# A change to a kernel

A Trainium2 kernel in raw Bass. Each change is traced through the code before it is run; then its result is given, and at the end why.

## The inputs

From the reference program:

~~~python
D_MODEL = 2048
BATCH = 1
SEQ = 256
DEPTH = 1
DEC_BATCH = 8
DEC_SEQ = 1
PAST_LEN = 2048
PAGE_SIZE = 128
A_HEADS = 12
A_HD = 64
A_W = A_HEADS * A_HD
BRANCHES = ((128, 1), (512, 4), (2048, 16))
MAX_WIN = max(w for w, _ in BRANCHES)
A_SCALE = A_HD ** -0.5
NUM_BUCKETS = 32
MAX_DISTANCE = MAX_WIN
POOL_WINDOWS = (2, 4, 8, 16)
POOL_G = len(POOL_WINDOWS)
POOL_W = D_MODEL - A_W
POOL_C = POOL_W // POOL_G
POOL_HIST = max(POOL_WINDOWS) - 1
IN_W = 3 * A_W + POOL_W
N_MEM = 256
X_HEADS = 4
X_HD = 128
X_W = X_HEADS * X_HD
X_SCALE = X_HD ** -0.5
N_GROUPS = 4
E_PER_GROUP = 8
N_EXPERTS = N_GROUPS * E_PER_GROUP
TOP_K = 2
D_EXPERT = 512
MOE_BLOCK = 128
EPS = 1e-6
kernel_name = "hymba_dilated_pool_hmoe_step"
~~~

The reference program's inputs, by name, type and shape:

~~~text
x_prompt: float32 [1, 256, 2048]
x_sample: float32 [8, 1, 2048]
cache_win_k: float32 [1, 8, 2048, 12, 64]
cache_win_v: float32 [1, 8, 2048, 12, 64]
state_pool: float32 [1, 8, 15, 1280]
cache_mem_k: float32 [1, 8, 256, 4, 128]
cache_mem_v: float32 [1, 8, 256, 4, 128]
mem_prompt: float32 [1, 256, 2048]
rel_bias: float32 [32, 12]
norm_mix_g: float32 [1, 2048]
w_in: float32 [1, 2048, 3584]
q_norm_g: float32 [1, 64]
k_norm_g: float32 [1, 64]
pool_w: float32 [1, 4, 320, 320]
pool_scale: float32 [1, 1280]
w_out: float32 [1, 2048, 2048]
norm_cross_g: float32 [1, 2048]
norm_mem_g: float32 [1, 2048]
w_cq: float32 [1, 2048, 512]
w_ck: float32 [1, 2048, 512]
w_cv: float32 [1, 2048, 512]
cq_norm_g: float32 [1, 128]
ck_norm_g: float32 [1, 128]
w_co: float32 [1, 512, 2048]
norm_ffn_g: float32 [1, 2048]
w_rg: float32 [1, 2048, 4]
b_rg: float32 [1, 4]
w_re: float32 [1, 2048, 32]
b_re: float32 [1, 32]
w_e_gate: float32 [1, 32, 2048, 512]
w_e_up: float32 [1, 32, 2048, 512]
w_e_down: float32 [1, 32, 512, 2048]
~~~

## The kernel

This version passes the check below. Parts that the changes do not touch are left out, as marked.

~~~python
from contextlib import ExitStack
import math
import numpy as np
import concourse.bass as bass
from concourse import mybir
F32 = mybir.dt.float32
I32 = mybir.dt.int32
U32 = mybir.dt.uint32
ALU = mybir.AluOpType
ACT = mybir.ActivationFunctionType
AX = mybir.AxisListType
P = 128
D = 2048
KT = D // P
SEQ = 256
PT = SEQ // P
NB = 8
TOK = SEQ + NB
TC = SEQ + 32
# ... lines 20 to 27 left out
WB = 2048
NM = 256
XH, XD = 4, 128
XW = XH * XD
NG, EG = 4, 8
NE = NG * EG
# ... lines 34 to 36 left out
BLK = 32
# ... lines 38 to 40 left out
BRANCHES = ((128, 1), (512, 4), (2048, 16))
# ... lines 42 to 47 left out
def bias_columns(dist):
    dist = np.asarray(dist)
    out = np.zeros((NBUCKET + 1, len(dist)), np.float32)
    for c, d in enumerate(dist):
        mult = sum(1 for w, s in BRANCHES if 0 <= d <= w and d % s == 0)
# ... lines 53 to 58 left out
DEC_ROWS = (P, 97, 96)
DEC_OFF = (0, P, P + 97)
NDEC = sum(DEC_ROWS)
# ... lines 62 to 107 left out
def hybrid_decoder_layer(nc, a):
    with ExitStack() as ctx:
# ... lines 110 to 114 left out
        xs_dram = nc.dram_tensor("moe_in", (NBLK * BLK, D), F32, kind="Internal").ap()
        ys_dram = nc.dram_tensor("moe_out", (NBLK * BLK, D), F32, kind="Internal").ap()
        ring = sb("ring", [P, 3, 8192])
        x3 = sb("x3", [P, 3, D])
        hT = sb("hT", [P, KT, TC])
# ... lines 120 to 134 left out
        st = sb("st", [P, 152])
# ... lines 136 to 140 left out
        hmT = slot2[:, 0:KT * NM].rearrange("p (k t) -> p k t", k=KT)
# ... lines 142 to 145 left out
        qkt_flat = qkT[:].rearrange("p a h t -> p (a h t)")
        rb = psm[:, 0, 0:H]
        rbs = psm[:, 0, 16:144].rearrange("p (i h) -> p i h", i=4)
# ... lines 149 to 154 left out
        zf = z[:].rearrange("p t n -> p (t n)")
        CK, CV, IN0 = 0, 1, 2
        POOLW = IN0 + NCH
        WOUT = POOLW + 1
        CQ, CO = WOUT + 4, WOUT + 5
# ... lines 160 to 175 left out
        memr = zf[:, 0:2 * D].rearrange("p (t n) -> p t n", t=2)
# ... lines 177 to 179 left out
        xq = zf[:, 0:3 * XW].rearrange("p (t n) -> p t n", t=3)
        xqT = zf[:, 1536:1536 + XH * SEQ].rearrange("p (h t) -> p h t", h=XH)
        xsq = zf[:, 2560:2560 + XW]
        oT = slot2[:, 0:XH * TC].rearrange("p (h t) -> p h t", h=XH)
        xprb = slot2[:, 1152:2176].rearrange("p (b j) -> p b j", b=2)
        xprT = slot2[:, 2176:3200].rearrange("p (b j) -> p b j", b=2)
        xkv = [zf[:, lo:lo + 2 * XW].rearrange("p (t n) -> p t n", t=2) for lo in (3072, 4096, 5120, 7168, 8192)]
# ... lines 187 to 189 left out
        xn = zf[:, 0:3 * D].rearrange("p (t n) -> p t n", t=3)
        M0 = 3 * D
        ffn_dump = zf[:, M0 + 900:M0 + 900 + D]
# ... lines 193 to 203 left out
        const_landed, x_landed = sem("const_landed"), sem("x_landed")
        w_landed = [sem("w_landed0"), sem("w_landed1")]
        v_filled, v_freed = sem("v_filled"), sem("v_freed")
        a_filled, a_freed = sem("a_filled"), sem("a_freed")
        dve_seq = sem("dve_seq")
        squared, mean_ready, root_ready, diag_ready = sem("squared"), sem("mean_ready"), sem("root_ready"), sem("diag_ready")
        zeros_ready, pads_ready = sem("zeros_ready"), sem("pads_ready")
# ... lines 211 to 213 left out
        keys_stored, rows_stored, stored = sem("keys_stored"), sem("rows_stored"), sem("stored")
# ... lines 215 to 220 left out
        keys_used, vals_used = sem("keys_used"), sem("vals_used")
# ... lines 222 to 225 left out
        xn_ready, exp_in, exp_out = sem("xn_ready"), sem("exp_in"), sem("exp_out")
# ... lines 227 to 243 left out
        def piece_landed(eng, i):
            n = i // 2 + 1
            if i % 2 == POOLW % 2 and i >= POOLW:
                n += POOL_DMAS - 1
            eng.wait_ge(w_landed[i % 2], 16 * n)
# ... lines 249 to 257 left out
        V_PRE = V_MK + 1 + 12
        QUERIES = {4: (0, 1, 2), 5: (3, 4, 5), 6: (6, 7)}
        V_QUERY = {4: 2 * 2, 5: 2 * 5, 6: 2 * 8}
# ... lines 261 to 267 stand in the diff
                eng.wait_ge(v_filled, V_MK + i)
            elif i < POOLW:
                n = i - IN0
                eng.wait_ge(v_filled, V_PRE + n + 1 + (FLIPS if n > 1 else 0) + V_QUERY.get(n, 0))
            elif i == POOLW:
                eng.wait_ge(a_filled, A_DEC - 1)
            elif i < CQ:
                eng.wait_ge(v_filled, V_WOUT - 12 + 3 * (i - WOUT + 1))
            else:
                eng.wait_ge(v_filled, {CQ: V_CQ, CO: V_CO}[i])
# ... lines 278 to 281 left out
        def xkv_ready(eng, j):
            eng.wait_ge(xkv_landed[j % XKVB], 16 * (j // XKVB + 1))
# ... lines 284 to 287 left out
        def _(sp):
            def big(i):
                if i >= 2:
                    piece_used(sp, i - 2)
                done = w_landed[i % 2]
                if IN0 <= i < POOLW:
                    n = i - IN0
                    src = a["w_in"][0][:, 512 * n:512 * n + 512].rearrange("(p k) n -> p k n", k=KT)
                elif i == POOLW:
                    g2 = a["pool_w"][0]
                    for c in range(2):
                        sp.dma_start(pw[:, 0:8, :].rearrange("p (g c) d -> p g c d", c=2)[:, :, c],
                                     g2[:, c * P:c * P + P, :].rearrange("g p d -> p g d")).then_inc(done, 16)
                    for o in range(2):
                        sp.dma_start(pw[64 * o:64 * o + 64, 8:10, :],
                                     g2[o:PG:2, 2 * P:PC, :].rearrange("g p d -> p g d")).then_inc(done, 16)
                    return
                elif WOUT <= i < CQ:
                    n = i - WOUT
                    src = a["w_out"][0][:, 512 * n:512 * n + 512].rearrange("(k p) n -> p k n", p=P)
                elif i < CO:
                    w = {CK: "w_ck", CV: "w_cv", CQ: "w_cq"}[i]
                    src = a[w][0].rearrange("(p k) n -> p k n", k=KT)
                else:
                    src = a["w_co"][0].rearrange("(k p) n -> p k n", p=P)
                    sp.dma_start(ring[:, i % 2, :].rearrange("p (k n) -> p k n", k=XH), src).then_inc(done, 16)
# ... lines 314 to 330 stand in the diff
                sp.dma_start(gqk[:, i, :], a[g].to_broadcast([P, HD])).then_inc(const_landed, 16)
            for i, g in enumerate(("cq_norm_g", "ck_norm_g")):
# ... lines 333 to 338 stand in the diff
            sp.wait_ge(brow_stored, 16)
            sp.dma_start(hankel.rearrange("p (h j) -> p h j", h=H),
                         bass.AP(tensor=bias_dram.tensor, offset=0, ap=[[1, P], [384, H], [1, SEQ]]))\
                .then_inc(bias_landed, 16)
            big(IN0)
# ... lines 344 to 346 left out
            for i in range(IN0 + 1, IN0 + 6):
                big(i)
            sp.wait_ge(qk_normed, 3)
            for dst, src in ((a["win_k_prompt"][0, 0].rearrange("(t p) h e -> p t (h e)", p=P), z[:, 0:2, AW:2 * AW]),
                             (a["win_k_sample"][0, :, WB - 1].rearrange("b h e -> b (h e)"), z[0:NB, 2, AW:2 * AW])):
                sp.dma_start(dst, src).then_inc(keys_stored, 16)
            for i in range(IN0 + 6, POOLW + 1):
                big(i)
            piece_used(sp, POOLW - 2)
            sp.dma_start(state[0:NB * HIST, :], a["state_pool"][0].rearrange("b s n -> (b s) n")).then_inc(state_landed, 16)
            sp.wait_ge(a_freed, A_MEM + 2 * NCH)
            sp.wait_ge(v_freed, V_IN)
            for dst, src in ((a["win_v_prompt"][0, 0].rearrange("(t p) h e -> p t (h e)", p=P), z[:, 0:2, 2 * AW:3 * AW]),
                             (a["win_v_sample"][0, :, WB - 1].rearrange("b h e -> b (h e)"), z[0:NB, 2, 2 * AW:3 * AW]),
                             (a["pool_prompt"][0, 0], z[P - HIST:P, 1, 3 * AW:IN_W]),
                             (a["pool_sample"][0, :, HIST - 1], z[0:NB, 2, 3 * AW:IN_W])):
                sp.dma_start(dst, src).then_inc(rows_stored, 16)
# ... lines 364 to 369 stand in the diff
                    sp.wait_ge(mem_stored, 2 * 16)
                    sp.dma_start(mv, a["mem_v_prompt"][0, 0].rearrange("(t p) h e -> p t (h e)", p=P)).then_inc(mv_landed, 16)
                    for w, lo, n in (("w_rg", 0, NG), ("w_re", NG, NE)):
                        sp.dma_start(wr[:, :, lo:lo + n], a[w][0].rearrange("(p k) n -> p k n", k=KT)).then_inc(router_landed, 16)
                    for w, lo, n in (("b_rg", 0, NG), ("b_re", NG, NE)):
                        sp.dma_start(b36[lo:lo + n, :], a[w][0].rearrange("(n o) -> n o", o=1)).then_inc(router_landed, 16)
            def expert_weights(i, e):
                first = isinstance(i, int)
                for half in range(2):
                    if first:
# ... lines 380 to 382 left out
                    for m, w in enumerate(("w_e_gate", "w_e_up")):
                        src = a[w][0][e] if first else a[w][0][bass.ds(e, 1)].rearrange("o k n -> (o k) n")
                        sp.dma_start(ring[:, half, 4096 * m:4096 * m + 4096].rearrange("p (k n) -> p k n", k=8),
# ... lines 386 to 400 left out
            for t in range(3):
                sp.wait_ge(x_final, t + 1)
                if t < 2:
                    sp.dma_start(a["y_prompt"][0, t * P:(t + 1) * P, :], x3[:, t, :]).then_inc(stored, 16)
                else:
                    sp.dma_start(a["y_sample"][:, 0], x3[0:NB, 2, :]).then_inc(stored, 16)
            sp.wait_ge(stored, 3 * 16)
            sp.wait_ge(copied, (2 * NB + 1) * 16)
            sp.wait_ge(keys_stored, 2 * 16)
            sp.wait_ge(rows_stored, 4 * 16)
# ... lines 411 to 417 stand in the diff
            def cache_copy(i):
                b, kv = i // 2, i % 2
                src = a[("cache_win_k", "cache_win_v")[kv]][0, b, 1:WB].rearrange("s h e -> (s h e)")
                dst = a[("win_k_sample", "win_v_sample")[kv]][0, b, 0:WB - 1].rearrange("s h e -> (s h e)")
                pool.dma_start(dst.rearrange("(p f) -> p f", p=96), src.rearrange("(p f) -> p f", p=96)).then_inc(copied, 16)
# ... lines 423 to 441 left out
            pool.wait_ge(a_freed, A_MEM + 2 * NCH)
            for b in range(NB):
                if b == 2:
# ... lines 445 to 448 left out
                    pool.wait_ge(a_freed, A_ATT)
                if b >= 3:
                    pool.wait_ge(vals_used, b - 2)
                window_rows(1, b, vbuf[b % 3], val_landed[b % 3])
            pool.dma_start(a["pool_sample"][0, :, 0:HIST - 1], a["state_pool"][0, :, 1:HIST]).then_inc(copied, 16)
            pool.wait_ge(a_freed, A_DEC)
# ... lines 455 to 458 left out
            for j in range(2 * NB):
# ... lines 460 to 464 left out
                if j >= XKVB:
                    if j - XKVB < NB:
                        pool.wait_ge(keys_used, NB + j - XKVB + 1)
                    else:
                        pool.wait_ge(vals_used, j - XKVB + 1)
                c = a[("cache_mem_k", "cache_mem_v")[kv]][0, b].rearrange("(t p) h e -> p t (h e)", p=P)
                pool.dma_start(xkv[j % XKVB], c).then_inc(xkv_landed[j % XKVB], 16)
# ... lines 472 to 474 left out
            pool.wait_ge(xn_ready, 3)
            pool.wait_ge(slots_ready, 1)
            for s in range(2):
                for t in range(3):
                    n = P if t < 2 else NB
                    pool.indirect_dma_start(xs_dram[:, :], bass.IndirectOffsetOnAxis(ap=slot_i[0:n, s, t:t + 1], axis=0),
                                            xn[0:n, t, :], None).then_inc(scattered, 16)
            pool.wait_ge(scattered, 6 * 16)
            def block_rows(i):
                if not isinstance(i, int):
                    pool.wait_ge(xt_filled, i)
                rows = xs_dram[0:BLK] if isinstance(i, int) else xs_dram[bass.ds(i * BLK, BLK)]
                for c in range(4):
                    pool.dma_start(xe[32 * c:32 * c + 32, :], rows[:, 512 * c:512 * c + 512]).then_inc(xe_landed, 16)
# ... lines 489 to 510 left out
        def _(pe):
            nv = na = nd = 0
            mm = nc.tensor.matmul
            def vbank():
                nonlocal nv
                if nv >= 4:
                    pe.wait_ge(v_freed, nv - 3)
                nv += 1
                return VB[(nv - 1) % 4]
            def abank():
                nonlocal na
                if na >= 4:
                    pe.wait_ge(a_freed, na - 3)
                na += 1
                return AB[(na - 1) % 4]
# ... lines 526 to 536 stand in the diff
                        for k in range(4):
                            last = mm(bk[:, P * k:P * k + P], cols[:, 4 * j + k, :], dg[:, t, :], start=True, stop=True)
                        last.then_inc(v_filled, 1)
            def project(xT, w, nk, tile, bk, filled):
                for k in range(nk):
                    last = mm(bk[:, :], xT[:, k, tile * P:tile * P + P], w[:, k, :], start=(k == 0), stop=(k == nk - 1))
                last.then_inc(filled, 1)
            def project_sample(xT, w, nk, bk, filled):
                for k in range(nk):
                    for c in range(4):
                        last = mm(bk[32 * c:32 * c + 32, 0:P], xT[:, k, SEQ:TC], w[:, k, P * c:P * c + P],
# ... lines 548 to 566 stand in the diff
                for j in range(2):
                    for t in range(2):
                        last = nc.tensor.transpose(bk[:, P * (2 * j + t):P * (2 * j + t) + P],
# ... lines 570 to 572 left out
            def query_row(rows, lo, n, b):
                bk = vbank()
                mm(bk[:, 0:n], ident[0:NB, b:b + 1].to_broadcast([NB, P]), rows[0:NB, 2, lo:lo + n], start=True, stop=True)\
                    .then_inc(v_filled, 1)
            for n in range(NCH):
                i = IN0 + n
                queries = iter(QUERIES.get(n, ()))
                def next_query():
                    for b in queries:
                        query_row(z, 0, 512, b)
# ... lines 583 to 593 left out
                if n == 1:
                    pe.wait_ge(bias_landed, 16)
                    for f in range(FLIPS):
                        mm(vbank()[:, :], flip, hankel[:, 512 * f:512 * f + 512], start=True, stop=True)\
                            .then_inc(v_filled, 1)
            def turn_scores(tiles, offs, base):
                pe.wait_ge(keys_used, NB * (base + 1))
                for hf in range(2):
# ... lines 602 to 604 left out
                    last.then_inc(v_filled, 1)
            def turn_probs(tiles, offs, base):
                for hf in range(2):
                    pe.wait_ge(s_probs, 2 * base + hf + 1)
                    bk = abank()
                    for t, n in enumerate(tiles):
# ... lines 611 to 619 left out
                            last = nc.tensor.transpose(bk[:, P * (2 * j + t):P * (2 * j + t) + P],
                                                       z[:, t, s * AW + P * (pair + j):s * AW + P * (pair + j) + P], ident[:])
                    last.then_inc(a_filled, 1)
# ... lines 623 to 631 stand in the diff
                        turn(s - 1)
                    if s >= 2:
                        value(s - 2)
            probs_seen = 0
            turned = {}
            def score_win(h):
                r = slice(64 * (h % 2), 64 * (h % 2) + 64)
                bk = vbank()
                mm(bk[:, 0:P], qkT[r, 0, h // 2, 0:P], qkT[r, 1, h // 2, 0:P], start=True, stop=True)
                mm(bk[:, P:3 * P], qkT[r, 0, h // 2, P:SEQ], qkT[r, 1, h // 2, :], start=True, stop=True)\
                    .then_inc(v_filled, 1)
# ... lines 643 to 648 left out
            def value_win(h):
                pe.wait_ge(a_freed, turned[h])
# ... lines 651 to 685 left out
            def values_of(b, tiles, widths, buf, banks):
# ... lines 687 to 691 left out
                if i < 3:
                    last.then_inc(vals_used, 1)
                else:
                    last.then_inc(v_filled, len(banks))
            def own_heads(masked_rows, ktiles):
                pe.wait_ge(v_freed, nv)
                bk = abank()
                for k in range(ktiles):
                    last = mm(bk[:, 4 * k:4 * k + 4], masked_rows[:, P * k:P * k + P], sel[:], start=True, stop=True)
                    if k == 0:
                        last.then_inc(vals_used, 1)
# ... lines 703 to 709 left out
            pe.wait_ge(a_freed, A_ATT + 2)
            for b in range(NB):
# ... lines 712 to 718 left out
                if b == 3:
                    pe.wait_ge(a_freed, na)
# ... lines 721 to 726 left out
            all_emptied()
            for i in range(WOUT, WOUT + 4):
                piece_landed(pe, i)
# ... lines 730 to 736 stand in the diff
            project_sample(hT, wk(CQ), KT, abank(), a_filled)
            project(hT, wk(CQ), KT, 1, vbank(), v_filled)
            pe.wait_ge(xq_normed, 3)
            for pair in range(2):
                bk = abank()
                for j in range(2):
                    for t in range(2):
                        last = nc.tensor.transpose(bk[:, P * (2 * j + t):P * (2 * j + t) + P],
                                                   xq[:, t, P * (2 * pair + j):P * (2 * pair + j) + P], ident[:])
                last.then_inc(a_filled, 1)
            all_emptied()
            def score_mem(h):
                bk = vbank()
                for t in range(2):
                    last = mm(bk[:, NM * t:NM * t + NM], xqT[:, h, P * t:P * t + P], mkT[:, h, :], start=True, stop=True)
                last.then_inc(v_filled, 1)
            def turn_mem(h):
                bk = abank()
                for m in range(2):
                    for t in range(2):
                        last = nc.tensor.transpose(bk[:, SEQ * m + P * t:SEQ * m + P * t + P],
                                                   xprb[:, h % 2, NM * t + P * m:NM * t + P * m + P], ident[:])
                last.then_inc(a_filled, 1)
                turned[h] = na
            def value_mem(h):
                if h == 0:
                    pe.wait_ge(mv_landed, 16)
                pe.wait_ge(a_freed, turned[h])
                bk = abank()
                for m in range(2):
                    last = mm(bk[:, 0:SEQ], mv[:, m, XD * h:XD * h + XD], xprT[:, h % 2, SEQ * m:SEQ * m + SEQ],
# ... lines 768 to 776 stand in the diff
                if b % 4 == 0:
                    banks = [vbank()]
                xkv_ready(pe, NB + b)
                values_of(b, (P, P), ((0, XW),), xkv[(NB + b) % XKVB], banks)
# ... lines 781 to 794 stand in the diff
            for k in range(KT):
                last = mm(bk[0:36, 0:TOK], wr[:, k, :], hT[:, k, 0:TOK], start=(k == 0), stop=(k == KT - 1))
            last.then_inc(v_filled, 1)
            pe.wait_ge(v_freed, nv)
            bk = vbank()
# ... lines 800 to 802 left out
            last.then_inc(v_filled, 1)
            pe.wait_ge(pairs_ready, 1)
            bk = vbank()
            pairs, before = rt[:, 0:96], rt[:, 96:224]
            mm(bk[:, 0:128], ones, before, start=True, stop=False)
            mm(bk[:, 0:96], tri[:], pairs, start=False, stop=True).then_inc(v_filled, 1)
            pe.wait_ge(over_cols_ready, 1)
            bk = vbank()
            mm(bk[:, 0:NE], ones[0:NE, :], rt[0:NE, 224:256], start=True, stop=True).then_inc(v_filled, 1)
            all_emptied()
            def expert(i):
                first = isinstance(i, int)
# ... lines 815 to 854 left out
        def _(act):
            na = nroot = nsq = 0
            def filled():
                nonlocal na
                na += 1
                act.wait_ge(a_filled, na)
                return AB[(na - 1) % 4]
            def freed(ins):
                ins.then_inc(a_freed, 1)
            def norm_squares(rows, tiles, dump, col):
                nonlocal nroot, nsq
                for t in range(tiles):
                    if t:
                        act.wait_ge(squared, nsq)
                    nsq += 1
                    nc.scalar.activation(dump, rows[:, t, :], ACT.Square, accum_out=st[:, col + t:col + t + 1])\
                        .then_inc(squared, 1)
                roots(st[:, col + 3:col + 3 + tiles], st[:, col + 6:col + 6 + tiles])
            def roots(src, dst):
                nonlocal nroot
                nroot += 1
                act.wait_ge(mean_ready, nroot)
                nc.scalar.activation(dst, src, ACT.Sqrt).then_inc(root_ready, 1)
            def head_squares(rows, t, n, width, dump, heads):
                nonlocal nsq
                nsq += 1
                nc.scalar.activation(dump[0:n, 0:width], rows[0:n, t, 0:width], ACT.Square).then_inc(squared, 1)
# ... lines 882 to 888 left out
            act.wait_ge(x_landed, 32)
            act.wait_ge(squared, nsq)
            norm_squares(x3, 3, norm_dump, 0)
            freed(nc.scalar.copy(mk[:, 0, :], filled()[:, :]))
            act.wait_ge(a_freed, na)
            act.wait_ge(v_freed, V_MK)
# ... lines 895 to 901 left out
            for n in range(NCH):
                if n == 3:
                    act.wait_ge(a_freed, na)
                    act.wait_ge(v_freed, V_PRE + 3 + FLIPS)
# ... lines 906 to 916 left out
            def sample_exps(base, width):
                for hf in range(2):
                    act.wait_ge(s_biased, 2 * base + hf + 1)
                    nc.scalar.activation(psm[:, hf, 0:width], psm[:, hf, 0:width], ACT.Exp, bias=st[:, 112 + hf:113 + hf],
                                         accum_out=st[:, 114 + hf:115 + hf]).then_inc(s_exped, 1)
            sample_exps(0, NDEC)
            heads_done = 0
            def attend(nh, parts, probs, turn, value):
                nonlocal heads_done
                for s in range(nh + 2):
                    if s < nh:
# ... lines 928 to 930 left out
                        for j, (lo, hi) in enumerate(parts):
                            last = nc.scalar.activation(probs[:, s % 2, lo:hi], probs[:, s % 2, lo:hi], ACT.Exp,
                                                        bias=st[:, 96 + q + j:97 + q + j],
                                                        accum_out=st[:, 104 + q + j:105 + q + j])
# ... lines 935 to 948 left out
            def probs_back(tiles):
                for hf in range(2):
                    bk = filled()
                    for t, n in enumerate(tiles):
                        last = nc.scalar.copy(s_in[0:n, t, hf, :], bk[0:n, P * t:P * t + P])
                    freed(last)
            def sample_out(dst, kts, hf):
                bk = filled()
                freed(nc.scalar.copy(dst[:, 0:kts, SEQ + 4 * hf:SEQ + 4 * hf + 4],
# ... lines 958 to 961 left out
            for kt in range(10):
                pool_map(kt)
# ... lines 964 to 972 stand in the diff
            act.wait_ge(v_freed, V_CQ)
            for t in range(3):
                if t:
                    act.wait_ge(xq_normed, t)
                head_squares(xq, t, P if t < 2 else NB, XW, xsq, XH)
            act.wait_ge(xq_normed, 3)
            for pair in range(2):
# ... lines 980 to 991 stand in the diff
            nc.scalar.activation(rt[:, 1312:1315], rt[:, 1312:1315], ACT.Exp).then_inc(exp_out, 1)
            def expert(i):
                first = isinstance(i, int)
# ... lines 995 to 999 left out
                if not first:
# ... lines 1001 to 1003 left out
                rows = ys_dram[0:BLK] if first else ys_dram[bass.ds(i * BLK, BLK)]
                for c in range(4):
                    act.dma_start(rows[:, 512 * c:512 * c + 512], yo[32 * c:32 * c + 32, :]).then_inc(y_stored, 16)
# ... lines 1007 to 1014 left out
        def _(dve):
            nv = nseq = nroot = nsq = 0
            V = nc.vector
            def filled():
                nonlocal nv
                nv += 1
                dve.wait_ge(v_filled, nv)
                return VB[(nv - 1) % 4]
            def link(ins):
                nonlocal nseq
                nseq += 1
                ins.then_inc(dve_seq, 1)
                dve.wait_ge(dve_seq, nseq)
            def mean_root(sums, mean, root, inv, n):
                nonlocal nroot
                V.tensor_scalar(mean, sums, 1.0 / n, EPS, ALU.mult, ALU.add).then_inc(mean_ready, 1)
# ... lines 1031 to 1046 stand in the diff
                        V.tensor_tensor(dst[:, 4 * j:4 * j + 4, P * t:P * t + n], src,
                                        gT[:, gain, 4 * j:4 * j + 4].unsqueeze(2).to_broadcast([P, 4, n]), ALU.mult)\
                            .then_inc(v_freed, 1)
            def head_norm(rows, t, n, heads, width, squares, gain, done):
                nonlocal nsq
                nsq += 1
                dve.wait_ge(squared, nsq)
                sm, mean, root, inv = (st[0:n, c:c + heads] for c in (128, 32, 64, 128))
                link(V.tensor_reduce(sm, squares[0:n, 0:heads * width].rearrange("p (h e) -> p h e", h=heads), AX.X, ALU.add))
                mean_root(sm, mean, root, inv, width)
                r3 = rows[0:n, t, 0:heads * width].rearrange("p (h e) -> p h e", h=heads)
                link(V.tensor_tensor(r3, r3, inv.unsqueeze(2).to_broadcast([n, heads, width]), ALU.mult))
                gs = [gain[0:n, g, :].unsqueeze(1) for g in (range(2) if heads == 2 * H else done[1])]
# ... lines 1060 to 1064 left out
            def sample_scores(buf, b, tiles, widths, heads_of, width):
                hf, i = b // 4, b % 4
                rows = buf[b % len(buf)]
                for (lo, n) in widths:
                    src = rows[:, :, lo:lo + n]
                    V.tensor_tensor(src, src, filled()[:, 0:n].unsqueeze(1).to_broadcast([P, tiles, n]), ALU.mult)\
                        .then_inc(v_freed, 1)
                dve.wait_ge(v_freed, nv)
                V.tensor_reduce(s_in[:, 0:tiles, hf, 32 * i:32 * i + heads_of],
                                rows.rearrange("p t (h e) -> p t h e", e=width), AX.X, ALU.add).then_inc(keys_used, 1)
            def sample_softmax(base, width, scale, rows):
                for hf in range(2):
                    bk = filled()
                    if rows is not None:
                        V.scalar_tensor_tensor(out=psm[:, hf, 0:width], in0=bk[:, 0:width], scalar=scale, in1=rows,
                                               op0=ALU.mult, op1=ALU.add).then_inc(v_freed, 1)
                    else:
                        V.tensor_scalar(psm[:, hf, 0:width], bk[:, 0:width], scale, None, ALU.mult).then_inc(v_freed, 1)
# ... lines 1083 to 1094 stand in the diff
            link(V.memset(rbs[32:33].rearrange("p i h -> p (i h)"), 1.0))
            dve.nop().then_inc(zeros_ready, 1)
# ... lines 1097 to 1105 stand in the diff
            for t in range(2):
                head_norm(mk, t, P, XH, XD, msq, gxx, (mk_normed, (1,)))
            V.tensor_copy(mv[:, 1, :], filled()[:, :]).then_inc(v_freed, 1)
# ... lines 1109 to 1115 stand in the diff
            V.memset(kbuf[1][96:P, 1:3], 0.0).then_inc(pads_ready, 1)
            for i in range(NCH):
                queries = iter(QUERIES.get(i, ()))
                def next_scores():
                    for b in queries:
                        key_ready(dve, b)
                        sample_scores(kbuf, b, 3, ((0, 512), (512, 256)), H, HD)
# ... lines 1123 to 1127 left out
                V.tensor_copy(z[:, 1, 512 * i:512 * i + 512], filled()[:, :]).then_inc(v_freed, 1)
                next_scores()
                for n in range(FLIPS if i == 1 else 0):
                    V.tensor_copy(bias_flat[:, 512 * n:512 * n + 512], filled()[:, :]).then_inc(v_freed, 1)
                if i == 2:
                    dve.wait_ge(v_freed, nv)
                    dve.wait_ge(a_freed, A_MEM + 2 * 3)
                    for t in range(3):
                        head_norm(z, t, P if t < 2 else NB, 2 * H, HD, sq, gqk, (qk_normed, None))
            assert nv == V_IN
# ... lines 1138 to 1143 stand in the diff
                for s in range(nh + 1):
                    if s < nh:
                        bk = filled()
                        if s >= 2:
                            dve.wait_ge(a_freed, a_before + turn_job(s - 2) + 1)
                        enter(s, bk)
                        dve.wait_ge(v_freed, nv)
                        q = 4 * (s % 2)
                        for j, (lo, hi) in enumerate(parts):
                            last = V.tensor_reduce(st[:, 116 + j:117 + j], probs[:, s % 2, lo:hi], AX.X, ALU.max)
                        link(last)
                        V.tensor_scalar(st[:, 96 + q:98 + q], st[:, 116:118], -1.0, None, ALU.mult).then_inc(biased, 1)
                    if s >= 1:
# ... lines 1157 to 1163 left out
                        for j, (lo, hi) in enumerate(parts):
                            last = V.tensor_scalar(probs[:, h % 2, lo:hi], probs[:, h % 2, lo:hi], st[:, 118 + j:119 + j],
                                                   None, ALU.mult)
                        last.then_inc(probs_ready, 1)
            def enter_win(h, bk):
                V.scalar_tensor_tensor(out=prb[:, h % 2, 0:P], in0=bk[:, 0:P], scalar=HD ** -0.5, in1=bias[:, h, P:SEQ],
                                       op0=ALU.mult, op1=ALU.add)
                V.scalar_tensor_tensor(out=prb[:, h % 2, P:3 * P], in0=bk[:, P:3 * P], scalar=HD ** -0.5, in1=bias[:, h, :],
                                       op0=ALU.mult, op1=ALU.add).then_inc(v_freed, 1)
            dve.wait_ge(keys_stored, 2 * 16)
            dve.wait_ge(a_freed, A_QKT)
            attend(H, ((0, P), (P, 3 * P)), prb, enter_win, A_QKT)
            def sample_mask(widths, out, m, a_before):
                for hf in range(2):
                    if hf:
                        dve.wait_ge(a_freed, a_before + 1)
                    for j, (lo, n) in enumerate(widths):
                        last = V.tensor_tensor(out[:, lo:lo + n], filled()[:, 0:n], m[:, lo:lo + n], ALU.mult)
# ... lines 1182 to 1203 stand in the diff
            for t in range(3):
                head_norm(xq, t, P if t < 2 else NB, XH, XD, xsq, gxx, (xq_normed, (0,)))
# ... lines 1206 to 1227 stand in the diff
            L36 = R(260, 36)
            pen, le, eq, c1, oh1, oh2 = R(370, 4), R(384, NE), R(480, NE), R(576, NE), R(672, NE), R(768, NE)
            lg2, ohg, m1, m2, cm = R(1300, 4), R(864, 4), R(880, 1), R(884, 1), R(888, 1)
# ... lines 1231 to 1233 left out
            base = moec[:, NE:2 * NE].unsqueeze(1).to_broadcast([P, 3, NE])
# ... lines 1235 to 1242 left out
            dve.nop().then_inc(v_freed, 1)
# ... lines 1244 to 1275 left out
            TT(before[:, 3 * NE:4 * NE], before[:, 2 * NE:3 * NE], pairs[:, 2, :], ALU.add).then_inc(pairs_ready, 1)
# ... lines 1277 to 1289 left out
            V.tensor_scalar(rt[0:NE, 224:256], tri[0:NE, 0:NE], cm[0:NE, 0, :], None, ALU.mult).then_inc(over_cols_ready, 1)
# ... lines 1291 to 1310 left out
            dve.nop().then_inc(v_freed, 2)
            dve.nop().then_inc(slots_ready, 1)
            def expert(i):
                first = isinstance(i, int)
# ... lines 1315 to 1317 left out
                V.tensor_tensor(XT.rearrange("p j (c s) -> p j c s", c=4), pb[0][:, :].rearrange("p (j c s) -> p j c s", j=4, c=4),
                                gT[:, 3, :].rearrange("p (c j) -> p j c", j=4).unsqueeze(3).to_broadcast([P, 4, 4, 32]),
                                ALU.mult).then_inc(xt_ready, 1)
                dve.wait_ge(gate_exp, i + 1)
                V.tensor_scalar(gd, ge, 1.0, None, ALU.add).then_inc(hid_seq, 1)
# ... lines 1323 to 1325 left out
                V.tensor_tensor(gd, pb[1][:, 0:P], gr, ALU.mult).then_inc(hid_seq, 1)
                dve.wait_ge(hid_seq, 3 * i + 3)
                V.tensor_tensor(hid, pb[1][:, P:2 * P], gd, ALU.mult).then_inc(hid_ready, 1)
# ... lines 1329 to 1369 left out
~~~

## The check

Each version is built for the chip and then run in the instruction-level simulator with its race detector on. The run must end, and the outputs must be finite and agree with the reference within bounds. A version can fail by a data race, a semaphore race, a deadlock, NaN or inf, wrong values, a read of memory that it has not written, or a refusal by the build. The simulator fills memory that was never written with NaN and refuses most reads of bytes that still belong to an earlier tile.

## Change 1, to the kernel above

~~~diff
--- before.py
+++ after.py
@@ -261,7 +261,9 @@
         V_IN = V_PRE + NCH + FLIPS + 2 * NB
         V_WOUT = V_IN + 2 + H + 4 + 12
         V_CQ = V_WOUT + 12 + 1
-        V_CO = V_CQ + XH + NB + 2 + 2 + 12
+        V_XP = V_CQ + XH
+        V_XR = V_XP + 8 + NB + 2 + 8
+        V_CO = V_XR + 2 + 4
         N_CONST = 22
         def piece_used(eng, i):
             if i < IN0:
@@ -314,17 +316,14 @@
                     return
                 sp.dma_start(wk(i), src).then_inc(done, 16)
             sp.dma_start(memr, a["mem_prompt"][0].rearrange("(t p) n -> p t n", p=P)).then_inc(mem_landed, 16)
-            sp.dma_start(x3[:, 0:2, :], a["x_prompt"][0].rearrange("(t p) n -> p t n", p=P)).then_inc(x_landed, 16)
-            sp.wait_ge(zeros_ready, 1)
-            sp.dma_start(x3[0:NB, 2, :], a["x_sample"][:, 0]).then_inc(x_landed, 16)
             for dst, src in ((ident[:], cc("ident")), (rb[0:NBUCKET], a["rel_bias"]),
                              (ohp[0:33], cc("ohp", 33)), (ohs[0:33], cc("ohs", 33)),
                              (tri[:], cc("tri")), (flip, cc("flip")), (moec[:], cc("moe")),
                              (poolsc[:].rearrange("p a g b -> p (a g b)"), cc("pools")), (sel[:], cc("sel"))):
                 sp.dma_start(dst, src).then_inc(const_landed, 16)
+            sp.wait_ge(zeros_ready, 1)
             for i in range(4):
                 sp.dma_start(rbs[0:NBUCKET, i, 0:H], a["rel_bias"]).then_inc(const_landed, 16)
-            big(0)
             for i, g in enumerate(("norm_mix_g", "norm_mem_g", "norm_cross_g", "norm_ffn_g")):
                 sp.dma_start(gT[:, i, :], a[g][0].rearrange("(p k) -> p k", k=KT)).then_inc(const_landed, 16)
             for i, g in enumerate(("q_norm_g", "k_norm_g")):
@@ -333,6 +332,7 @@
                 sp.dma_start(gxx[:, i, :], a[g].to_broadcast([P, XD])).then_inc(const_landed, 16)
             with nc.allow_non_contiguous_dma(reason="1280 scale values, one per partition"):
                 sp.dma_start(psc[:], a["pool_scale"][0].rearrange("(k p) -> p k", p=P)).then_inc(const_landed, 16)
+            big(0)
             big(1)
             sp.wait_ge(v_freed, 2)
             sp.dma_start(bias_dram[:, :], brow[0:H, :]).then_inc(brow_stored, 16)
@@ -364,6 +364,7 @@
             sp.wait_ge(keys_stored, 2 * 16)
             sp.wait_ge(a_freed, A_QKT)
             sp.dma_start(poolc, cc("pool")).then_inc(poolc_landed, 16)
+            sp.wait_ge(rows_stored, 4 * 16)
             for i in range(WOUT, CO + 1):
                 big(i)
                 if i == WOUT + 2:
@@ -411,7 +412,7 @@
             sp.wait_ge(mem_stored, 2 * 16)
         @block.gpsimd
         def _(pool):
-            pool.wait_ge(zeros_ready, 2)
+            pool.wait_ge(zeros_ready, 3)
             piece_used(pool, CK)
             pool.dma_start(xs_dram.rearrange("(p r) n -> p (r n)", p=P).rearrange("p (r n) -> p r n", n=512),
                            zero_row.unsqueeze(1).to_broadcast([P, NBLK * BLK // P * D // 512, 512])).then_inc(xs_zeroed, 16)
@@ -526,11 +527,11 @@
             def all_emptied():
                 pe.wait_ge(v_freed, nv)
                 pe.wait_ge(a_freed, na)
-            def norm_turn(rows, tiles):
+            def norm_turn(rows, first, end):
                 nonlocal nd
                 nd += 1
                 pe.wait_ge(diag_ready, nd)
-                for t in range(tiles):
+                for t in range(first, end):
                     cols = rows[:, t, :].rearrange("p (m k) -> p k m", k=KT)
                     for j in range(4):
                         bk = vbank()
@@ -548,19 +549,19 @@
                                   start=(k == 0), stop=(k == nk - 1))
                 last.then_inc(filled, 1)
             pe.wait_ge(const_landed, 16 * N_CONST)
-            pe.wait_ge(zeros_ready, 2)
+            pe.wait_ge(zeros_ready, 3)
             bk = vbank()
             mm(bk[0:H, 0:384], rb[0:33], ohp[0:33, :], start=True, stop=True).then_inc(v_filled, 1)
             bk = vbank()
             mm(bk[:, 0:NDEC], rbs[0:33].rearrange("p i h -> p (i h)"), ohs[0:33, :], start=True, stop=True)\
                 .then_inc(v_filled, 1)
-            norm_turn(memr, 2)
+            norm_turn(memr, 0, 2)
             all_emptied()
             for i in (CK, CV):
                 piece_landed(pe, i)
                 project(hmT, wk(i), KT, 0, abank(), a_filled)
                 project(hmT, wk(i), KT, 1, vbank(), v_filled)
-            norm_turn(x3, 3)
+            norm_turn(x3, 0, 3)
             pe.wait_ge(mk_normed, 2)
             for pair in range(2):
                 bk = abank()
@@ -623,9 +624,10 @@
             all_emptied()
             def attend(nh, score, turn, value):
                 nonlocal probs_seen
+                score(0)
                 for s in range(nh + 2):
-                    if s < nh:
-                        score(s)
+                    if s + 1 < nh:
+                        score(s + 1)
                     if 1 <= s <= nh:
                         probs_seen += 1
                         pe.wait_ge(probs_ready, probs_seen)
@@ -730,7 +732,7 @@
                 project(mixT, wk(i), KT, 0, vbank(), v_filled)
                 project(mixT, wk(i), KT, 1, vbank(), v_filled)
                 project_sample(mixT, wk(i), KT, vbank(), v_filled)
-            norm_turn(x3, 3)
+            norm_turn(x3, 0, 3)
             all_emptied()
             piece_landed(pe, CQ)
             project(hT, wk(CQ), KT, 0, abank(), a_filled)
@@ -768,9 +770,15 @@
                               start=(m == 0), stop=(m == 1))
                 last.then_inc(a_filled, 1)
             attend(XH, score_mem, turn_mem, value_mem)
-            for b in range(NB):
-                query_row(xq, 0, XW, b)
+            pe.wait_ge(a_freed, na)
+            piece_landed(pe, CO)
+            wo = ring[:, CO % 2, :].rearrange("p (k n) -> p k n", k=XH)
+            for n in range(4):
+                for t in range(2):
+                    project(oT, wo[:, :, 512 * n:512 * n + 512], XH, t, vbank(), v_filled)
+                    query_row(xq, 0, XW, 2 * n + t)
             turn_scores((P, P), (0, P), 1)
+            norm_turn(x3, 0, 2)
             turn_probs((P, P), (0, P), 1)
             pe.wait_ge(a_freed, na)
             for b in range(NB):
@@ -781,14 +789,9 @@
                 if b % 4 == 3:
                     own_heads(xmasked, XH)
             all_emptied()
-            piece_landed(pe, CO)
-            wo = ring[:, CO % 2, :].rearrange("p (k n) -> p k n", k=XH)
             for n in range(4):
-                w = wo[:, :, 512 * n:512 * n + 512]
-                project(oT, w, XH, 0, vbank(), v_filled)
-                project(oT, w, XH, 1, vbank(), v_filled)
-                project_sample(oT, w, XH, vbank(), v_filled)
-            norm_turn(x3, 3)
+                project_sample(oT, wo[:, :, 512 * n:512 * n + 512], XH, vbank(), v_filled)
+            norm_turn(x3, 2, 3)
             all_emptied()
             pe.wait_ge(router_landed, 4 * 16)
             bk = vbank()
@@ -964,9 +967,17 @@
                 if kt == 1:
                     sample_out(mixT, H // 2, 0)
             sample_out(mixT, H // 2, 1)
-            act.wait_ge(v_freed, V_WOUT)
-            norm_squares(x3, 3, zf[:, 0:D], 0)
-            act.wait_ge(squared, nsq)
+            def chunk_squares(n, tiles):
+                nonlocal nsq
+                act.wait_ge(squared, nsq)
+                for t in tiles:
+                    nsq += 1
+                    nc.scalar.activation(qkt_flat[:, 512 * t:512 * t + 512], x3[:, t, 512 * n:512 * n + 512], ACT.Square,
+                                         accum_out=st[:, 12 + 4 * t + n:13 + 4 * t + n]).then_inc(squared, 1)
+            for n in range(4):
+                act.wait_ge(v_freed, V_WOUT - 12 + 3 * (n + 1))
+                chunk_squares(n, range(3))
+            roots(st[:, 3:6], st[:, 6:9])
             freed(nc.scalar.copy(xq[:, 0, :], filled()[:, :]))
             sample_rows(xq, filled(), 0)
             act.wait_ge(a_freed, na)
@@ -980,12 +991,18 @@
                 freed(nc.scalar.copy(xqT[:, 2 * pair:2 * pair + 2, :].rearrange("p j t -> p (j t)"), filled()[:, :]))
             attend(XH, ((0, NM), (NM, 2 * NM)), xprb, lambda h: freed(nc.scalar.copy(xprT[:, h % 2, :], filled()[:, :])),
                    lambda h: freed(nc.scalar.copy(oT[:, h, 0:SEQ], filled()[:, 0:SEQ])))
+            for n in range(4):
+                act.wait_ge(v_freed, V_XP + 4 * n + 3)
+                chunk_squares(n, range(2))
             sample_exps(1, NM)
+            roots(st[:, 3:5], st[:, 6:8])
             probs_back((P, P))
             for hf in range(2):
                 sample_out(oT, XH, hf)
-            act.wait_ge(v_freed, V_CO)
-            norm_squares(x3, 3, ffn_dump, 0)
+            for n in range(4):
+                act.wait_ge(v_freed, V_XR + 2 + n + 1)
+                chunk_squares(n, range(2, 3))
+            roots(st[:, 5:6], st[:, 8:9])
             act.wait_ge(exp_in, 1)
             nc.scalar.activation(rt[:, 1300:1312], rt[:, 1300:1312], ACT.Exp).then_inc(exp_out, 1)
             act.wait_ge(exp_in, 2)
@@ -1031,16 +1048,19 @@
                 nroot += 1
                 dve.wait_ge(root_ready, nroot)
                 link(V.reciprocal(inv, root))
-            def norm_scales(tiles, col=0):
+            def norm_scales(first, end, col=0, chunks=1):
                 nonlocal nsq
-                nsq += tiles
+                nsq += (end - first) * chunks
                 dve.wait_ge(squared, nsq)
-                mean_root(*(st[:, col + c:col + c + tiles] for c in (0, 3, 6, 9)), D)
-                for t in range(tiles):
+                if chunks > 1:
+                    link(V.tensor_reduce(st[:, first:end], st[:, 12 + 4 * first:12 + 4 * end].rearrange("p (t n) -> p t n", n=4),
+                                         AX.X, ALU.add))
+                mean_root(*(st[:, col + c + first:col + c + end] for c in (0, 3, 6, 9)), D)
+                for t in range(first, end):
                     last = V.tensor_scalar(dg[:, t, :], ident[:], st[:, col + 9 + t:col + 10 + t], None, ALU.mult)
                 last.then_inc(diag_ready, 1)
-            def norm_rows(tiles, gain, dst):
-                for t in range(tiles):
+            def norm_rows(first, end, gain, dst):
+                for t in range(first, end):
                     for j in range(4):
                         n = P if t < 2 else 32
                         src = filled()[:, :].rearrange("p (k m) -> p k m", k=4)[:, :, 0:n]
@@ -1083,12 +1103,13 @@
                     dve.wait_ge(v_freed, nv)
                     link(V.tensor_reduce(st[:, 120:121], psm[:, hf, 0:width], AX.X, ALU.max))
                     V.tensor_scalar(st[:, 112 + hf:113 + hf], st[:, 120:121], -1.0, None, ALU.mult).then_inc(s_biased, 1)
+            def sample_probs(base, width):
                 for hf in range(2):
                     dve.wait_ge(s_exped, 2 * base + hf + 1)
                     link(V.reciprocal(st[:, 122 + hf:123 + hf], st[:, 114 + hf:115 + hf]))
                     V.tensor_scalar(psm[:, hf, 0:width], psm[:, hf, 0:width], st[:, 122 + hf:123 + hf], None, ALU.mult)\
                         .then_inc(s_probs, 1)
-            V.memset(rbs[0:32].rearrange("p i h -> p (i h)"), 0.0)
+            V.memset(rbs[0:32].rearrange("p i h -> p (i h)"), 0.0).then_inc(zeros_ready, 1)
             V.memset(x3[:, 2, :], 0.0).then_inc(zeros_ready, 1)
             V.memset(s_in[:].rearrange("p a b c -> p (a b c)"), 0.0)
             V.memset(rb[32:33], 1.0)
@@ -1097,9 +1118,9 @@
             dve.wait_ge(const_landed, 16 * N_CONST)
             V.tensor_copy(brow[0:H, :], filled()[0:H, 0:384]).then_inc(v_freed, 1)
             V.tensor_copy(biasS, filled()[:, 0:NDEC]).then_inc(v_freed, 1)
-            norm_scales(2, 12)
-            norm_rows(2, 1, hmT)
-            norm_scales(3)
+            norm_scales(0, 2, 12)
+            norm_rows(0, 2, 1, hmT)
+            norm_scales(0, 3)
             V.tensor_copy(mk[:, 1, :], filled()[:, :]).then_inc(v_freed, 1)
             assert nv == V_MK
             dve.wait_ge(v_freed, nv)
@@ -1109,7 +1130,7 @@
             dve.wait_ge(v_freed, nv)
             dve.wait_ge(a_freed, 2)
             dve.nop().then_inc(mk_normed, 1)
-            norm_rows(3, 0, hT)
+            norm_rows(0, 3, 0, hT)
             assert nv == V_PRE
             piece_used(dve, CV)
             V.memset(kbuf[0][96:P, 1:3], 0.0)
@@ -1138,6 +1159,7 @@
             dve.wait_ge(keys_used, NB)
             V.memset(mixT[:, :, TOK:TC], 0.0)
             sample_softmax(0, NDEC, HD ** -0.5, biasS)
+            sample_probs(0, NDEC)
             heads_done = 0
             def attend(nh, parts, probs, enter, a_before):
                 nonlocal heads_done
@@ -1182,22 +1204,24 @@
                         last.then_inc(v_freed, 1)
             dve.wait_ge(mask_landed, 16)
             sample_mask(((0, 512), (512, 256)), masked, mask, A_SEL - 1)
-            def add_rows(n, p_rows):
+            def add_prompt(n, t):
                 c = slice(512 * n, 512 * n + 512)
-                for t in range(2):
-                    V.tensor_tensor(x3[:, t, c], filled()[:, :], x3[:, t, c], ALU.add).then_inc(v_freed, 1)
+                V.tensor_tensor(x3[:, t, c], filled()[:, :], x3[:, t, c], ALU.add).then_inc(v_freed, 1)
+            def add_sample(n):
                 bk = filled()
                 for j in range(4):
                     d = x3[0:NB, 2, 512 * n + P * j:512 * n + P * j + P]
                     last = V.tensor_tensor(d, bk[32 * j:32 * j + NB, 0:P], d, ALU.add)
                 last.then_inc(v_freed, 1)
             for n in range(4):
-                add_rows(n, None)
+                add_prompt(n, 0)
+                add_prompt(n, 1)
+                add_sample(n)
             dve.wait_ge(v_freed, nv)
             assert nv == V_WOUT
             V.memset(oT[:, :, TOK:TC], 0.0)
-            norm_scales(3)
-            norm_rows(3, 2, hT)
+            norm_scales(0, 3, chunks=4)
+            norm_rows(0, 3, 2, hT)
             V.tensor_copy(xq[:, 1, :], filled()[:, :]).then_inc(v_freed, 1)
             assert nv == V_CQ
             dve.wait_ge(v_freed, nv)
@@ -1206,22 +1230,32 @@
             attend(XH, ((0, NM), (NM, 2 * NM)), xprb,
                    lambda h, bk: V.tensor_scalar(xprb[:, h % 2, :], bk[:, :], XD ** -0.5, None, ALU.mult).then_inc(v_freed, 1),
                    A_XQT)
-            for b in range(NB):
-                xkv_ready(dve, b)
-                sample_scores(xkv, b, 2, ((0, XW),), XH, XD)
+            for n in range(4):
+                for t in range(2):
+                    add_prompt(n, t)
+                    xkv_ready(dve, 2 * n + t)
+                    sample_scores(xkv, 2 * n + t, 2, ((0, XW),), XH, XD)
             sample_softmax(1, NM, XD ** -0.5, None)
+            norm_scales(0, 2, chunks=4)
+            sample_probs(1, NM)
+            norm_rows(0, 2, 3, hT)
+            assert nv == V_XR
             dve.wait_ge(mask_landed, 32)
             sample_mask(((0, XW),), xmasked, xmask, A_XQT + 2 * XH + 2)
+            def expert_rows(t):
+                V.tensor_scalar(xn[:, t, :].rearrange("p (k m) -> p k m", k=KT), x3[:, t, :].rearrange("p (m k) -> p k m", k=KT),
+                                st[:, 9 + t:10 + t], None, ALU.mult).then_inc(xn_ready, 1)
+            dve.wait_ge(vals_used, 2 * NB)
+            expert_rows(0)
+            expert_rows(1)
             for n in range(4):
-                add_rows(n, None)
+                add_sample(n)
             dve.wait_ge(v_freed, nv)
             assert nv == V_CO
-            norm_scales(3)
-            norm_rows(3, 3, hT)
+            norm_scales(2, 3, chunks=4)
+            norm_rows(2, 3, 3, hT)
             V.memset(ones, 1.0)
-            for t in range(3):
-                V.tensor_scalar(xn[:, t, :].rearrange("p (k m) -> p k m", k=KT), x3[:, t, :].rearrange("p (m k) -> p k m", k=KT),
-                                st[:, 9 + t:10 + t], None, ALU.mult).then_inc(xn_ready, 1)
+            expert_rows(2)
             dve.wait_ge(router_landed, 4 * 16)
             V.tensor_scalar(LT, filled()[0:36, 0:TOK], b36, None, ALU.add).then_inc(v_freed, 1)
             R = lambda lo, n: rt[:, lo:lo + 3 * n].rearrange("p (t n) -> p t n", t=3)
~~~

### Trace

1. Hunks in order.
 - Constants: `V_XP = V_CQ + XH`, `V_XR = V_XP + 8 + NB + 2 + 8`, `V_CO = V_XR + 2 + 4`.
 - SP start: three lines go, namely the load of `x3[:, 0:2, :]` (`x_landed`), `sp.wait_ge(zeros_ready, 1)`, and the load of `x3[0:NB, 2, :]` (`x_landed`). `sp.wait_ge(zeros_ready, 1)` comes back before the four `rbs` loads. `big(0)` moves behind the `psc` load.
 - SP later: `sp.wait_ge(rows_stored, 4 * 16)` before the `WOUT` pieces.
 - Pool: waits `zeros_ready` 3.
 - PE: `norm_turn(rows, first, end)`; `zeros_ready` 3; `score(0)` and then `score(s + 1)`; the `w_co` prompt projections interleaved with sample queries; `norm_turn(x3, 0, 2)` and `(2, 3)`; sample projections last.
 - ACT: `chunk_squares` into `st` columns 12 to 23, dump in `qkt_flat`; roots split.
 - DVE: `norm_scales(first, end, col, chunks)`, `norm_rows(first, end, ...)`, `sample_probs` split off, an increment on the `rbs` memset, `add_prompt`/`add_sample`, `expert_rows`.

2. Constants by count. After `V_CQ`, the attention takes 4 fills. The loop over n and t takes 8 projections and 8 queries, `turn_scores` takes 2, and `norm_turn(x3, 0, 2)` takes 2 × 4 = 8. That is 26 = 8 + NB + 2 + 8, so `V_XR` agrees. Then come 2 mask fills and 4 sample projections, giving `V_CO = V_XR + 6`. DVE consumes them in the same order: add, score, add, score.

3. `zeros_ready`. DVE raises it at the `rbs` memset (1), the `x3[:, 2, :]` memset (2), and `dve.nop()` (3). SP needs 1 before it writes `rbs[0:NBUCKET, i, 0:H]`, and value 1 sits on the memset that clears those bytes. Pool and PE need 3, which is the old final event renumbered. One engine makes all three increments, in order. Whether a left-out line waits on this semaphore is not visible.

4. Who writes `x3` now? Before, the two writers were `sp.dma_start(x3[:, 0:2, :], a["x_prompt"]...).then_inc(x_landed, 16)` and `sp.dma_start(x3[0:NB, 2, :], a["x_sample"][:, 0]).then_inc(x_landed, 16)`. Both are removed lines. Is there an added line anywhere with `a["x_prompt"]`, `a["x_sample"]` or `x_landed`? Every added line in the hunks of SP, Pool, PE, ACT and DVE was searched, and none has them.

5. Could the replacement sit in a left-out part? An added line must show in a hunk, and the hunk offsets can be checked. The SP hunk is 314,17 to 316,14, with 4 lines out and 1 in. The next starts 333 to 332 and adds one, so 364 to 364 follows. It adds one, and 411 goes to 412. The Pool region carries +1 up to 526 to 527. The PE hunks reach 781 to 789 and lose 5, leaving +3, and the next hunk is 964 to 967. So nothing was inserted between 795 and 963, which holds ACT's opening. The regions agree: the two loads were deleted, not moved.

6. What waits for them? ACT still has `act.wait_ge(x_landed, 32)` directly ahead of `norm_squares(x3, 3, norm_dump, 0)`. The old total was 16 + 16 = 32, exactly the two removed DMAs. A DMA completion adds 16, and the Trainium skill's DMA page says only the full count means that all the data has landed. With no load issued, the printed lines leave `x_landed` at 0. For a left-out line to supply 32 as well, the old program would have had surplus increments on that semaphore; no printed line suggests one.

7. Follow the stop outward. ACT is held at that wait. It has done the memory squares, so `norm_scales(0, 2, 12)` and `norm_rows(0, 2, 1, hmT)` on DVE can finish. DVE then enters `norm_scales(0, 3)` with `nsq` at 2 + 3 = 5 and waits `squared` for 5. The three further increments would come from ACT after the stuck wait, so DVE stops before the diagonal is made.

8. PE: `project(hmT, wk(i), KT, 0, abank(), a_filled)` for CK and CV can run once the pieces land. Then `norm_turn(x3, 0, 3)` waits `diag_ready` 2, and DVE never raises it. SP moves on to the bias store, because `v_freed` 2 is reached, and later stops at `piece_used` for pieces that PE never consumes. Nothing downstream can raise `x_landed`.

9. Does an earlier failure come first? `big(0)` merely lands later; its `w_landed[0]` count is still 16 for piece 0. The constants still total their old number, since no `const_landed` load is added or removed. The memory norm keeps `col=12` with scale columns 21 and 22. No read of `x3` by ACT happens before the wait, so unloaded contents are not consumed. Nothing printed fails sooner.

10. Remaining places. `chunk_squares(n, range(2))` waits `V_XP + 4 * n + 3`: for n = 0 the third release is the add of t = 1; for n = 3 it is 15, again the t = 1 add. The sample one waits `V_XR + 2 + n + 1`, past 2 masks and the add n. Those closings hold. Partial columns 12 + 4t + n span 12 to 23 and stay clear of 32 and up.

11. PE's early `score(s + 1)` keeps the fill order 0, 1, 2, ..., matching DVE's order, and `vbank()` still waits for its bank's earlier release. The split of `sample_probs` has DVE run `norm_scales(0, 2, chunks=4)` between softmax and probs, while ACT runs `chunk_squares`, `sample_exps`, `roots`. ACT needs `s_biased` before the roots, and DVE has raised it by then. No cycle appears.

12. `expert_rows(0)` overwrites `zf` regions that held `xq` and the `xkv` buffers. It follows `dve.wait_ge(vals_used, 2 * NB)`, which stands after all the value products. No new hazard is established there.

13. Weighing: the later reorganisation counts out, but ACT's wait for `x_landed` 32 has lost both of its producers on every schedule. The forecast is a hang early in the run, with ACT at `x_landed`, DVE at `squared` and PE at `diag_ready`.

Verdict before the run: it deadlocks (chance of passing: 4 in 100).

### Result

The version deadlocked.

~~~text
DeadlockException: Deadlock detected!
simulate(): machine quiescent with 11 timeline(s) still parked — deadlock:
  The program has branches, so an instruction said to be still to come may never run.
  Core 0: ACT is stuck at I-3069 (EventSemaphore, just before kernel.py:873): x_landed (Sem101) is 0 and must be >= 32. Nothing found on this core adds to it.
  Core 0: PE is stuck at I-627 (EventSemaphore, just before kernel.py:539): diag_ready (Sem112) is 1 and must be >= 2. DVE I-3584 (TensorScalarPtr, kernel.py:1060) would add 1, but comes 4 instructions after I-3578, where DVE is stuck; 3 more instructions would add to it.
  Core 0: DVE is stuck at I-3578 (TensorScalarPtr, kernel.py:1047): squared (Sem109) is 2 and must be >= 5. ACT I-3070 (Activation, kernel.py:873) would add 1, but comes 1 instruction after I-3069, where ACT is stuck; 34 more instructions would add to it.
  Core 0: SP is stuck at I-85 (DMACopy, kernel.py:345): mk_normed (Sem119) is 0 and must be >= 3. DVE I-3597 (TensorTensor, kernel.py:1083) would add 1, but comes 11 inst
~~~

## Trying a fix

Trace steps 4 to 8 found it: the message's ACT wait, x_landed 0 against 32, has lost both 16-count loads of x3. Missing squares leave DVE's squared at 2 of 5 and PE's diag_ready at 1 of 2. Restored loads must respect renumbered zeros_ready: the sample load needs 2.

~~~diff
--- before.py
+++ after.py
@@ -335,4 +335,7 @@
             big(0)
             big(1)
+            sp.dma_start(x3[:, 0:2, :], a["x_prompt"][0].rearrange("(t p) n -> p t n", p=P)).then_inc(x_landed, 16)
+            sp.wait_ge(zeros_ready, 2)
+            sp.dma_start(x3[0:NB, 2, :], a["x_sample"][:, 0]).then_inc(x_landed, 16)
             sp.wait_ge(v_freed, 2)
             sp.dma_start(bias_dram[:, :], brow[0:H, :]).then_inc(brow_stored, 16)
~~~

The two loads supply exactly 32 on x_landed, so ACT can square x3, DVE can build the diagonals and PE can turn them. The loads stand behind big(1), keeping the constants and first weights ahead, and before the wait for v_freed 2. DVE raises zeros_ready to 2 without needing SP, so the new wait closes no cycle. The remaining risk is a fault in the later interleaving of sample attention and output projection, which the early stop hid. Chance of passing: 88 in 100.

The patched version passed the check.

The pass confirms that the two loads, with `zeros_ready` 2 ahead of the sample one, cure the hang. It does not prove each later hunk alone, and the patched version was not run on a chip. Nothing of the change is given up. The new wait orders the sample load after the `x3[:, 2, :]` memset and delays SP little: `sp.wait_ge(v_freed, 2)` follows, and DVE makes those releases after both counted memsets.

## Why change 1 failed

The rule comes from the code and the message: a wait needs increments that reach its value. The debugging page of the Trainium skill lists unsatisfiable semaphore waits among causes of hangs. Before the change SP issued both loads itself, the sample one behind `zeros_ready` 1, which then marked the `x3[:, 2, :]` memset. A chip would hang too, unless a stale value happened to satisfy the wait (not run), in which case `x3` would hold no input.

The trace in hindsight. Steps 4 to 6 decided it: no added line replaces the loads, the hunk offsets leave no room in ACT's opening, and 32 had only those two sources.
Step 8 is false at "later stops at `piece_used` for pieces that PE never consumes": the message parks SP on `mk_normed`, which DVE raises. That wait is in left-out lines, so the step was a guess.
Step 4 is false where it calls the two loads "the two writers" of `x3`: DVE also writes it, with the `x3[:, 2, :]` memset and the `add_rows` adds. The two loads were the ones that bring in the input and raise `x_landed`, which is what the verdict needs.
Step 6 is false at "directly ahead of": `act.wait_ge(squared, nsq)` stands between.
Step 12 is false where it has `expert_rows(0)` overwrite the `xkv` buffers: that call writes `zf` columns 0 to 2047, where `xq` was, while the first `xkv` buffer starts at 3072 and is overwritten by `expert_rows(1)`, columns 2048 to 4095. Both calls follow the `vals_used` wait.
The recounts of 26 fills, V_XR + 6, and thresholds 3 and 15 hold.
The result settles step 6's doubt about a hidden increment. The patched version adds only the loads and a wait, so its pass clears the conclusions of steps 10 to 12 as far as the check goes.

To carry over. When a start-up sequence is reordered, look for the added line that replaces each removed `then_inc`, and sum the increments that remain against each wait. When an increment is inserted earlier on a counted semaphore, also recheck what each waited value now means.
